# A change to a kernel

A Trainium2 kernel in raw Bass. Each change is traced through the code before it is run; then its result is given, and at the end why.

## The inputs

From the reference program:

~~~python
D_MODEL = 1024
BATCH = 1
SEQ = 256
DEPTH = 2
DEC_BATCH = 1
DEC_SEQ = 256
PAST_LEN = 128
GRID_W = 64
Q_BLOCK = 128
ROPE_THETA = 10000.0
EPS = 1e-6
N_HEADS_A = 8
N_KV_HEADS_A = 2
HEAD_DIM_A = 64
N_HEADS_B = 8
QK_NOPE_DIM = 64
QK_ROPE_DIM = 32
V_DIM_B = 64
Q_LORA = 256
KV_LORA = 128
WIDTH_A = N_HEADS_A * HEAD_DIM_A
WIDTH_B = N_HEADS_B * V_DIM_B
D_MIX = WIDTH_A + WIDTH_B
KV_WIDTH_A = N_KV_HEADS_A * HEAD_DIM_A
D_IN = WIDTH_A + 2 * KV_WIDTH_A + Q_LORA + KV_LORA + QK_ROPE_DIM
D_FF = 2816
CONV_W = 3
N_MOD = 6
kernel_name = "hybrid_gqa_mla_convffn_encoder"
_drawn_inputs = setup_inputs
def setup_inputs(seed: int = 0) -> dict:
    key = jax.random.key(seed)
    ks = jax.random.split(key, 24)
    f32 = jnp.float32
    def nrm(k, shape, scale):
        return jax.random.normal(k, shape, f32) * scale
    def gain(k, shape):
        return 1.0 + 0.02 * jax.random.normal(k, shape, f32)
    return {
        "x_prompt": nrm(ks[0], (BATCH, SEQ, D_MODEL), 1.0),
        "x_sample": nrm(ks[1], (DEC_BATCH, DEC_SEQ, D_MODEL), 1.0),
        "c_prompt": nrm(ks[2], (BATCH, D_MODEL), 1.0),
        "c_sample": nrm(ks[3], (DEC_BATCH, D_MODEL), 1.0),
        "w_ada": nrm(ks[4], (DEPTH, D_MODEL, N_MOD * D_MODEL), 0.02),
        "b_ada": nrm(ks[5], (DEPTH, N_MOD * D_MODEL), 0.01),
        "g_attn": gain(ks[6], (DEPTH, D_MODEL)),
        "w_in": nrm(ks[7], (DEPTH, D_MODEL, D_IN), D_MODEL ** -0.5),
        "g_q_a": gain(ks[8], (DEPTH, HEAD_DIM_A)),
        "g_k_a": gain(ks[9], (DEPTH, HEAD_DIM_A)),
        "g_cq": gain(ks[10], (DEPTH, Q_LORA)),
        "w_uq": nrm(ks[11], (DEPTH, Q_LORA, N_HEADS_B * (QK_NOPE_DIM + QK_ROPE_DIM)), Q_LORA ** -0.5),
        "g_ckv": gain(ks[12], (DEPTH, KV_LORA)),
        "w_ukv": nrm(ks[13], (DEPTH, KV_LORA, N_HEADS_B * (QK_NOPE_DIM + V_DIM_B)), KV_LORA ** -0.5),
        "g_out_a": gain(ks[14], (DEPTH, WIDTH_A)),
        "g_out_b": gain(ks[15], (DEPTH, WIDTH_B)),
        "w_o": nrm(ks[16], (DEPTH, D_MIX, D_MODEL), D_MIX ** -0.5),
        "g_ffn": gain(ks[17], (DEPTH, D_MODEL)),
        "w_up": nrm(ks[18], (DEPTH, D_MODEL, 2 * D_FF), D_MODEL ** -0.5),
        "conv_w": nrm(ks[19], (DEPTH, CONV_W, 2 * D_FF), CONV_W ** -0.5),
        "conv_b": nrm(ks[20], (DEPTH, 2 * D_FF), 0.01),
        "w_down": nrm(ks[21], (DEPTH, D_FF, D_MODEL), D_FF ** -0.5),
        "g_final": gain(ks[22], (D_MODEL,)),
    }
def setup_inputs(seed=0):
    import zlib
    import numpy as np
    out = dict(_drawn_inputs(seed))
    spreads = {}
    factors = {'g_attn': 8.0,
     'g_q_a': 8.0,
     'g_k_a': 8.0,
     'g_cq': 8.0,
     'g_ckv': 6.842,
     'g_out_a': 7.082,
     'g_out_b': 7.209,
     'g_ffn': 5.532,
     'conv_b': 8.0,
     'g_final': 2.821}
    for name, (base, spread) in spreads.items():
        noise = np.random.default_rng([zlib.crc32(name.encode()), seed]).standard_normal(out[name].shape)
        drawn = base * np.exp(spread * noise) if base else spread * noise
        out[name] = __import__('jax').numpy.asarray(drawn.astype(out[name].dtype))
    for name, factor in factors.items():
        out[name] = (out[name] * factor).astype(out[name].dtype)
    return out
~~~

## The kernel

This version passes the check below. Parts that the changes do not touch are left out, as marked.

~~~python
from contextlib import ExitStack
import concourse.bass as bass
import numpy as np
from concourse import mybir
F32 = mybir.dt.float32
F32R = mybir.dt.float32r
ALU = mybir.AluOpType
ACT = mybir.ActivationFunctionType
AX_X = mybir.AxisListType.X
P = 128
D_MODEL = 1024
DEPTH = 2
SEQ = 256
NSEQ = 2
T = NSEQ * SEQ
TT = T // P
KD = D_MODEL // P
# ... lines 18 to 29 left out
FT = D_FF // P
N_MOD = 6
# ... lines 32 to 39 left out
S_CHUNK = [0, KD // 2, KD]
LAT_BANK = (2, 3, 2)
SLOT = 1024
RING = 4
GROUPS = [8, 8, 6]
S_IN = 0
# ... lines 46 to 55 left out
SLOTS = _at
assert sum(GROUPS) == FT
PC_GATTN = 0
PC_GFFN = PC_GATTN + KD
PC_GOUT = PC_GFFN + KD
PC_GCQ = PC_GOUT + KD
PC_GCKV = PC_GCQ + 2
PC_BADA = PC_GCKV + 1
PC_CW = PC_BADA + N_MOD * KD
PC_CB = PC_CW + 3 * 2 * FT
NPC = PC_CB + 2 * FT
SHIFT_A, SCALE_A, GATE_A, SHIFT_F, SCALE_F, GATE_F = range(N_MOD)
PAIRS = [("a", s, (p, p + 4)) for s in range(NSEQ) for p in range(4)]
PAIRS += [("b", s, (h, h + 1)) for s in range(NSEQ) for h in range(0, HEADS, 2)]
# ... lines 70 to 72 left out
def fills_before(j):
    return sum(1 if PAIRS[i][0] == "a" else 2 for i in range(j))
FILLS = fills_before(NP)
QK_BLOCKS = [(0, 0, 8), (1, 8, 2)]
ORDER = [(0, SCALE_A), (0, GATE_A), (0, SHIFT_F), (0, SCALE_F), (0, GATE_F),
# ... lines 78 to 83 stand in the diff
TAIL = KD - 4
N_UPD = TAIL + 2 * (KD - TAIL)
def ada_plan():
    plan = [(("in", 1), 6, 2), (("in", 2), S_UQ, 2)]
    plan += [(("unit", i), S_WO - 1, 1) for i in range(NP + 1)]
    plan += [(("wo", m), S_WO + m, 1) for m in range(1, TAIL)]
# ... lines 90 to 94 left out
    plan = [((0,) + key, at, n) for key, at, n in plan]
    plan += [((1, "unit", i), SLOTS + S_WO - 1, 1) for i in range(1, KD + 1)]
    plan += [((1, "up", 0, i), SLOTS + S_UP[0] + 2 * i, 1) for i in range(GROUPS[0])]
# ... lines 98 to 100 left out
ADA_SLOT_AT = [0] * KD + [at for _, at, n in ADA_PLAN for _ in range(n)]
N_ADA = KD * len(ORDER)
assert len(ADA_SLOT_AT) == N_ADA, len(ADA_SLOT_AT)
AHEAD = 2 * RING
def behind(k):
    at = ADA_SLOT_AT[k - ADA_RING]
    if k < KD + ADA_RING:
        return RING + k - KD
    attention = at - at % SLOTS + S_WO - 1
# ... lines 110 to 115 left out
def plan_banks(L, count):
# ... lines 117 to 137 left out
    for m in range(TAIL):
        take(("wo", m), 4 + m % 2)
    for i in range(N_UPD - TAIL):
        take(("wo_half", i), HALF_BANKS[i % 3])
    for g, n in enumerate(GROUPS):
# ... lines 143 to 145 left out
        for m in range(KD if g < len(GROUPS) - 1 else TAIL):
            take(("down", g, m), 4 + m % 2)
    for i in range(N_UPD - TAIL):
        take(("down_half", i), HALF_BANKS[i % 3])
    return use
# ... lines 151 to 157 stand in the diff
        def sem(name):
            return ctx.enter_context(nc.semaphore(name))
        def put(name, shape, dt=F32, at=None):
            size = 4 * int(np.prod(shape[1:]))
            if at is None:
                at = base[0]
                base[0] += (size + 31) // 32 * 32
            return nc.alloc_sbuf_tensor_at(name, shape, dt, offset=at)
        x = put("x", [P, KD, T])
        at_h = base[0]
        h_hi = put("h_hi", [P, KD, T], F32R)
        h_lo = put("h_lo", [P, KD, T], F32R)
        at_act = base[0]
        a_hi = put("a_hi", [P, 8, T], F32R)
        a_lo = put("a_lo", [P, 8, T], F32R)
        w_raw = put("w_raw", [P, RING, SLOT])
        w_hi = put("w_hi", [P, RING, SLOT], F32R)
        w_lo = put("w_lo", [P, RING, SLOT], F32R)
        ada_raw = put("ada_raw", [P, 4, SLOT])
        c_all = put("c_all", [P, NSEQ, SLOT])
        ada_prod = put("ada_prod", [P, SLOT])
        at_proj = base[0]
        proj = put("proj", [P, TT, D_IN])
        at_o = base[0]
        o_sb = put("o_sb", [P, TT, D_MODEL])
        rstd = put("rstd", [P, TT])
        root = put("root", [P, TT])
        ssum = put("ssum", [P, T])
        mod = put("mod", [P, DEPTH, N_MOD, KD, NSEQ])
        cact = put("cact", [P, KD, NSEQ])
        par = put("par", [P, DEPTH, NPC])
        gqk = put("gqk", [P, DEPTH, 2, HD])
        gfin = put("gfin", [P, KD])
        tab = put("tab", [P, 2, 2 * (HD + ROT)])
        ident = put("ident", [P, P])
        ones = put("ones", [P, P])
        eps = put("eps", [P, 1])
# ... lines 195 to 197 left out
        cg_sg = put("cg_sg", [P, DEPTH, 2, 2, 2, HD])
        st_lat = put("st_lat", [P, 2, 8])
        st_qk = put("st_qk", [P, 2, 40])
        st_o = put("st_o", [P, 2, 8])
        nmx = put("nmx", [P, NP, 4])
# ... lines 203 to 208 stand in the diff
        qb = put("qb", [P, TT, HEADS, QK_B], at=at_h)
        kb = put("kb", [P, TT, HEADS, QK_B], at=at_h + 12288)
        vb = put("vb", [P, TT, HEADS, VW], at=at_h + 24576)
        at_att = at_act + 128
        ct_hi = put("ct_hi", [P, 3, T], F32R, at=at_att)
        ct_lo = put("ct_lo", [P, 3, T], F32R, at=at_att + 6144)
        prob = put("prob", [P, 2, 4, SEQ], at=at_att)
        prob_t = put("prob_t", [P, 2, 2, 2, SEQ], at=at_att + 8192)
        qk_t = put("qk_t", [P, 2, 2, 2, SEQ], at=at_att + 16384)
        ka_t = put("ka_t", [P, T], at=at_att + 24576)
        qb_tmp = put("qb_tmp", [P, TT, HEADS, ROT], at=at_att + 26624)
        shift0 = put("shift0", [P, KD, SLOT], at=at_act)
        junk_o = put("junk_o", [P, 512], at=at_cg)
# ... lines 222 to 228 stand in the diff
        u_sb = put("u_sb", [P, 2, 2, T], at=at_proj)
        sil = put("sil", [P, 2, T], at=at_proj + 8192)
        af = put("af", [P, 2, T], at=at_proj + 12288)
        ps = ctx.enter_context(nc.psum_tensor("ps", [P, 8, 512], F32))
        def qk_stat(r, h0, nh):
# ... lines 234 to 239 left out
            return cg_sg[:, L, 1]
        cos_b = tab[:, 0, 2 * HD:].rearrange("p (e d) -> p e d", e=2)
        sin_b = tab[:, 1, 2 * HD:].rearrange("p (e d) -> p e d", e=2)
        c_landed = sem("c_landed")
        shift0_landed = [sem(f"shift0_landed{k}") for k in range(KD)]
# ... lines 245 to 251 stand in the diff
        tables_ready = sem("tables_ready")
        raw_landed = [sem(f"raw_landed{j}") for j in range(RING)]
        raw_free = sem("raw_free")
        hi_done = sem("hi_done")
        split_done = sem("split_done")
        slot_free = sem("slot_free")
# ... lines 258 to 263 stand in the diff
        free = [sem(f"bank_free{b}") for b in range(8)]
        const_ready = sem("const_ready")
        ssum_ready = sem("ssum_ready")
        sums_full = sem("sums_full")
        roots_full = sem("roots_full")
        rstd_ready = sem("rstd_ready")
        root_ready = sem("root_ready")
# ... lines 271 to 300 left out
        sq_ready = sem("sq_ready")
# ... lines 302 to 324 left out
        def _(sp):
            def load_ada(n_vec, kt):
                sp.wait_ge(ada_used, 8 * n_vec + kt + 1)
                sp.dma_start(ada_raw[:, kt % 4, :], ada_slots[8 * n_vec + kt]).then_inc(ada_landed[kt % 4], 16)
            def load_slot(n):
                j = n % RING
                sp.wait_ge(raw_free, n + 1)
# ... lines 332 to 364 stand in the diff
                load_slot(n)
                for k in range(KD, N_ADA):
                    if ADA_BEHIND[k - KD] == n:
                        load_ada(k // KD, k % KD)
            stores = [(0, 0, 4), (0, 4, 8), (1, 0, 4), (1, 4, 6), (1, 6, 7), (1, 7, 8)]
            for s, k0, k1 in stores:
                c = slice(s * SEQ, (s + 1) * SEQ)
                sp.wait_ge(y_done, KD * s + k1)
                sp.dma_start(y_t[:, k0:k1, c], x[:, k0:k1, c]).then_inc(stored, 16)
            sp.wait_ge(stored, 16 * len(stores))
        @block.gpsimd
        def _(pool):
            nc.gpsimd.memset(ones[:], 1.0)
            nc.gpsimd.memset(eps[:], EPS)
            nc.gpsimd.memset(va[:, :, :, HD:VW], 1.0)
            nc.gpsimd.drain()
            pool.sem_inc(const_ready, 1)
            pool.sem_inc(raw_free, RING)
            pool.wait_ge(c_ready, 1)
            def lo_slot(j, n):
                pool.wait_ge(hi_done, n + 1)
                for q in range(4):
                    c = slice(q * SLOT // 4, (q + 1) * SLOT // 4)
                    nc.gpsimd.tensor_tensor(w_lo[:, j, c], w_raw[:, j, c], w_hi[:, j, c].bitcast(F32), ALU.subtract)
                nc.gpsimd.drain()
                pool.sem_inc(raw_free, 1)
                pool.sem_inc(split_done, 1)
# ... lines 392 to 399 left out
            def head_tables():
# ... lines 401 to 413 left out
                pool.sem_inc(tables_ready, 1)
            for L in range(DEPTH):
# ... lines 416 to 425 left out
                for t in range(TT):
                    for f in range(2):
                        nc.gpsimd.tensor_tensor(rot_view(qb_tmp[:, t], f), rot_view(qb[:, t, :, NOPE:], 1 - f),
                                                rot_view(sin_b[:, t % 2:t % 2 + 1, :], f).broadcast_to(
                                                    [P, HEADS, 2, ROT // 4]), ALU.mult)
                nc.gpsimd.drain()
                for t in range(TT):
                    nc.gpsimd.tensor_tensor(qb[:, t, :, NOPE:], qb[:, t, :, NOPE:],
                                            cos_b[:, t % 2:t % 2 + 1, :].broadcast_to([P, HEADS, ROT]), ALU.mult)
                    nc.gpsimd.memset(vb[:, t, :, HD:VW], 1.0)
                    nc.gpsimd.tensor_copy(kb[:, t, :, NOPE:], kr_rot[:, t:t + 1, :].broadcast_to([P, HEADS, ROT]))
                nc.gpsimd.drain()
                nc.gpsimd.tensor_tensor(qb[:, :, :, NOPE:], qb[:, :, :, NOPE:], qb_tmp[:], ALU.add)
                nc.gpsimd.drain()
                pool.sem_inc(b_ready, 1)
                lo_slots(L * SLOTS + S_WO + 3, L * SLOTS + SLOTS)
        @block.tensor
        def _(pe):
            mm = nc.tensor.matmul
            pe.sem_inc(slot_free, RING - 1)
            def slot(L, s):
                pe.wait_ge(split_done, L * SLOTS + s + 1)
                return (L * SLOTS + s) % RING
            def product(out, stat, mov, first, last, release=0):
                hh = mm(out, stat[0], mov[0], start=first, stop=False)
                hl = mm(out, stat[0], mov[1], start=False, stop=False)
                if release >= 1:
                    hh.then_inc(slot_free, 1)
                if release >= 2:
# ... lines 455 to 469 stand in the diff
                last.then_inc(roots_full, 1)
            def norm_tail(n, half_tile):
                for m in range(TAIL, KD):
                    half_tile(m, 0, int(m == TAIL))
                for m in range(TAIL, KD):
                    half_tile(m, 1, int(m > TAIL))
                    if m == TAIL:
                        norm_sums(n, 0)
                    if m == TAIL + 1:
                        norm_roots(n, 0)
            def latent_transposes(L, i):
                wait_free(pe, L, ("lat", i))
                for t in range(TT):
                    last = nc.tensor.transpose(ps[:, LAT_BANK[i], t * P:t * P + P], proj[:, t, i * P:i * P + P], ident[:])
                last.then_inc(full[LAT_BANK[i]], 1)
            def output_transposes(L, k):
                pe.wait_ge(o_ready, 2 * L + k // 4 + 1)
                wait_free(pe, L, ("ot", k))
                for t in range(TT):
                    last = nc.tensor.transpose(ps[:, k % 4, t * P:t * P + P], o_sb[:, t, k * P:k * P + P], ident[:])
# ... lines 490 to 509 left out
            def half_down(L, m, s, release):
                g = len(GROUPS) - 1
                key = ("down_half", m - TAIL + s * (KD - TAIL))
# ... lines 513 to 519 left out
            def down_tile(L, g, m, ks, release):
# ... lines 521 to 525 left out
                for k in ks:
                    if m == 0:
                        pe.wait_ge(a_ready, L * FT + sum(GROUPS[:g]) + k + 1)
                    last = product(ps[:, bank(key), :], [r[:, j, k * P:k * P + P] for r in (w_hi, w_lo)],
                                   [r[:, k, :] for r in (a_hi, a_lo)], k == 0, k == n - 1, release * int(k == ks[0]))
# ... lines 531 to 536 stand in the diff
                if j >= 2:
                    pe.wait_ge(shift_done, j - 1)
# ... lines 539 to 553 stand in the diff
                    return product(out, [r[:, k, t * P:t * P + P] for r in (h_hi, h_lo)], w, first, last, release)
                if L == 0:
                    for k in range(KD):
                        if k + 2 < KD:
                            shift_tile(k + 2)
# ... lines 559 to 566 left out
                for s in range(NSEQ if L > 0 else 0):
# ... lines 568 to 731 left out
                for g, n in enumerate(GROUPS):
# ... lines 733 to 762 left out
                    with pe.Fori(peeled, n // 2) as it:
                        for e in range(2):
                            for half in range(2):
                                key = ("up", g, e, half)
                                pe.wait_ge(split_done, 4 * it + (L * SLOTS + S_UP[g] + 2 * e + half + 1))
                                wait_free(pe, L, key, it)
                                j = (L * SLOTS + S_UP[g] + 2 * e + half) % RING
# ... lines 770 to 778 left out
                    for m in range(2, KD if g < len(GROUPS) - 1 else TAIL):
                        down_tile(L, g, m, range(n), 1)
                norm_tail(2 * L + 2, lambda m, s, release: half_down(L, m, s, release))
            norm_sums(2 * DEPTH, 1)
            norm_roots(2 * DEPTH, 1)
        @block.scalar
        def _(act):
            A = nc.scalar.activation
            prepared = [0]
            def prepare(func):
                n = prepared[0]
# ... lines 790 to 796 stand in the diff
                L, half = divmod(n, 2)
                sh, sc = (SHIFT_A, SCALE_A) if half == 0 else (SHIFT_F, SCALE_F)
                c = slice(s * SEQ, (s + 1) * SEQ)
                if k0 == 0:
                    act.wait_ge(mod_ready, max(ADA_NUMBER[(L, sc)], ADA_NUMBER[(L, sh)]) + 1)
                for k in range(k0, k1):
                    act.wait_ge(xn_ready, 16 * n + 8 * s + k + 1)
                    A(h_hi[:, k, c], xn[:, k % 4, c], ACT.Identity, bias=mod[:, L, sh, k, s:s + 1]).then_inc(h_hi_ready, 1)
            def square(n, e):
                act.wait_ge(x_upd, N_UPD * (n - 1) + e + 1)
                if N_UPD * (n - 1) + e >= 2:
                    act.wait_ge(sq_q, N_UPD * (n - 1) + e - 1)
                m, c = e, slice(0, T)
                if e >= TAIL:
                    s, m = divmod(e - TAIL, KD - TAIL)
                    m, c = m + TAIL, slice(s * SEQ, (s + 1) * SEQ)
                A(sq_x[:, e % 2, c], x[:, m, c], ACT.Square).then_inc(sq_ready, 1)
            def norm(n, L, s_next):
                root_of_norm(n, 0)
                square(n, N_UPD - 4)
                split_hi(L, s_next)
                square(n, N_UPD - 3)
                if n == 2 * DEPTH:
                    square(n, N_UPD - 2)
                    square(n, N_UPD - 1)
                    root_of_norm(n, 1)
# ... lines 823 to 826 left out
                square(n, N_UPD - 2)
                make_h(n, 0, 3, 4)
                split_hi(L, s_next + 2)
                make_h(n, 0, 4, 5)
                square(n, N_UPD - 1)
                make_h(n, 0, 5, 6)
                split_hi(L, s_next + 3)
                make_h(n, 0, 6, KD)
                root_of_norm(n, 1)
                make_h(n, 1, 0, KD)
            def hi_slot(j, n, landed):
                act.wait_ge(slot_free, n + 1)
                act.wait_ge(raw_landed[j], landed)
                nc.scalar.copy(w_hi[:, j, :], w_raw[:, j, :]).then_inc(hi_done, 1)
            def split_hi(L, s):
                n = L * SLOTS + s
                if n < DEPTH * SLOTS:
                    hi_slot(n % RING, n, 16 * (n // RING + 1))
            def stats(g, t):
                A(junk_o[:], o_sb[:, t, 512 * g:512 * g + 512], ACT.Square, scale=512 ** -0.5,
                  accum_out=st_o[:, 0, 2 * t + g:2 * t + g + 1])
                nc.scalar.drain()
            def group_root(g):
                A(st_o[:, 1, g::2], st_o[:, 0, g::2], ACT.Sqrt, bias=eps[:]).then_inc(o_root, 1)
            def output_hi(L, k):
                wait_full(act, L, ("ot", k))
# ... lines 853 to 876 stand in the diff
                    act.wait_ge(xn_ready, 2 * k + s + 1)
                    A(h_hi[:, k, c], xn[:, k % 4, c], ACT.Identity,
                      bias=mod[:, 0, SHIFT_A, k, s:s + 1]).then_inc(h_hi_ready, 1)
                if k + 1 < KD:
                    take_shift(k + 1)
                if k in (0, 2, 4):
                    split_hi(0, 1 + k // 2)
                if k == 6:
                    split_hi(0, 4)
            for L in range(DEPTH):
                for s in range(4 if L > 0 else 5, 7):
                    split_hi(L, s)
                def root_of_heads(b):
                    _, h0, nh = QK_BLOCKS[b]
                    act.wait_ge(qk_ms, len(QK_BLOCKS) * L + b + 1)
                    A(qk_stat(1, h0, nh), qk_stat(0, h0, nh), ACT.Sqrt, bias=eps[:], scale=1.0 / HD).then_inc(qk_root, 1)
                def latent_hi(i):
                    wait_full(act, L, ("lat", i))
                    A(ct_hi[:, i, :], ps[:, LAT_BANK[i], :], ACT.Identity,
                      scale=par[:, L, PC_GCQ + i:PC_GCQ + i + 1]).then_inc(ct_hi_ready, 1)
                def take_keys_values(b):
                    wait_full(act, L, ("kv", b))
                    kv2 = ps[:, b, :].rearrange("p (t c) -> p t c", t=2)
                    A(sq_k[:, 2 * b:2 * b + 2, :], kv2[:, :, 0:P], ACT.Square).then_inc(qk_sq, 1)
                    nc.scalar.copy(va[:, 2 * b:2 * b + 2, :, 0:HD],
                                   kv2[:, :, P:2 * P].rearrange("p t (g d) -> p t g d", g=2)).then_inc(va_ready, 1)
                for t in range(TT):
                    wait_full(act, L, ("proj", 0, t))
                    A(sq_qk[:, t, :], ps[:, t, :], ACT.Square).then_inc(qk_sq, 1)
# ... lines 906 to 910 left out
                for t in range(TT):
                    wait_full(act, L, ("proj", 1, t))
                    A(junk[:, 0:Q_LORA], ps[:, 4 + t, 0:Q_LORA], ACT.Square, scale=Q_LORA ** -0.5,
                      accum_out=st_lat[:, 0, t:t + 1])
                    nc.scalar.drain()
                    A(junk[:, 0:KV_LORA], ps[:, 4 + t, Q_LORA:Q_LORA + KV_LORA], ACT.Square, scale=KV_LORA ** -0.5,
                      accum_out=st_lat[:, 0, 4 + t:5 + t])
                    nc.scalar.drain()
                A(st_lat[:, 1, :], st_lat[:, 0, :], ACT.Sqrt, bias=eps[:]).then_inc(lat_sq, 1)
# ... lines 920 to 927 left out
                for s in range(2):
                    for t in range(TT):
                        wait_full(act, L, ("uq", s, t))
                        A(qb[:, t, 4 * s:4 * s + 4, :], ps[:, 4 + t, 0:4 * QK_B].rearrange("p (h d) -> p h d", h=4),
                          ACT.Identity, scale=QK_B ** -0.5).then_inc(free[4 + t], 1)
# ... lines 933 to 946 left out
                act.sem_inc(free[7], 1)
                act.sem_inc(ka_ready, 1)
                def take_fill(j, part):
# ... lines 950 to 958 left out
                    act.sem_inc(qt_ready, 1)
                for i in range(-1, NP + 1):
# ... lines 961 to 979 left out
                    if 0 <= i < NP:
                        act.wait_ge(max_ready, NP * L + i + 1)
                        for c in range(4):
                            A(prob[:, i % 2, c, :], ps[:, S_BANK[i % 2] + c // 2, (c % 2) * SEQ:(c % 2 + 1) * SEQ],
                              ACT.Exp, bias=nmx[:, i, c:c + 1]).then_inc(exp_ready, 1)
# ... lines 985 to 1009 left out
                for g, n in enumerate(GROUPS):
                    first = sum(GROUPS[:g])
                    with act.Fori(0, n // 2) as it:
                        for e in range(2):
                            tile = L * FT + first + e
                            for half in range(2):
# ... lines 1016 to 1018 left out
                                A(u_sb[:, e, half, :], ps[:, bank(key), :], ACT.Identity,
                                  bias=par[:, L, bass.ds(ft + PC_CB, 1)],
                                  scale=par[:, L, bass.ds(ft + (PC_CW + 2 * FT), 1)]).then_inc(mid_tap, 1)
                            act.wait_ge(taps_done, 2 * it + (tile + 1))
                            A(sil[:, e, :], u_sb[:, e, 1, :], ACT.Silu).then_inc(sil_ready, 1)
                            act.wait_ge(af_ready, 2 * it + (tile + 1))
                            nc.scalar.copy(a_hi[:, bass.ds(2 * it + e, 1), :], af[:, e:e + 1, :]).then_inc(a_hi_ready, 1)
# ... lines 1026 to 1042 left out
        def _(dve):
# ... lines 1044 to 1049 left out
            def ada_slot(n, j):
                dve.wait_ge(ada_landed[j % 4], 16 * (2 * n + j // 4 + 1))
# ... lines 1052 to 1056 left out
                dve.sem_inc(ada_used, 1)
# ... lines 1058 to 1065 left out
            def ada_half_slot(n, q):
# ... lines 1067 to 1070 left out
                dve.wait_ge(ada_landed[q % 4], 16 * (2 * n + q // 4 + 1))
                for t in range(2):
                    for s in range(NSEQ):
                        V.scalar_tensor_tensor(out=ada_prod[:, 512 * s:512 * s + 512],
                                               in0=ada_raw[:, q % 4, 512 * t:512 * t + 512], scalar=1.0,
                                               in1=ps[:, 6 + s, :], op0=ALU.mult, op1=ALU.mult,
                                               accum_out=part[:, half, 2 * (q % 4) + t, s:s + 1])
                    V.drain()
                dve.sem_inc(ada_used, 1)
# ... lines 1080 to 1083 left out
            def finish(L, v, total):
                m = mod[:, L, v, :, :]
                bias = par[:, L, PC_BADA + v * KD:PC_BADA + (v + 1) * KD]
# ... lines 1087 to 1095 left out
                dve.sem_inc(mod_ready, 1)
            def root_inverse(n, s):
                dve.wait_ge(root_ready, 2 * n + s + 1)
                V.reciprocal(rstd[:, 2 * s:2 * s + 2], root[:, 2 * s:2 * s + 2]).then_inc(rstd_ready, 1)
            def scaled(n, s, k):
# ... lines 1101 to 1104 left out
                V.scalar_tensor_tensor(out=xn[:, k % 4, c], in0=x[:, k, c],
                                       scalar=mod[:, L, (SCALE_A, SCALE_F)[half], k, s:s + 1],
                                       in1=ps[:, 6 + s, 0:SEQ], op0=ALU.mult, op1=ALU.mult).then_inc(xn_ready, 1)
            def residual(n, s, k):
# ... lines 1109 to 1111 left out
                V.scalar_tensor_tensor(out=h_lo[:, k, c], in0=xn[:, k % 4, c],
                                       scalar=mod[:, L, (SHIFT_A, SHIFT_F)[half], k, s:s + 1],
                                       in1=h_hi[:, k, c].bitcast(F32), op0=ALU.add, op1=ALU.subtract).then_inc(h_ready, 1)
# ... lines 1115 to 1120 left out
            def norm(n, key, half_key, gate, between):
# ... lines 1122 to 1125 left out
                def first(k0, k1):
# ... lines 1127 to 1142 left out
                dve.sem_inc(ssum_ready, 1)
# ... lines 1144 to 1157 left out
                dve.sem_inc(ssum_ready, 1)
# ... lines 1159 to 1166 left out
            def final(s, k0, k1):
                c = slice(s * SEQ, (s + 1) * SEQ)
                if k0 == 0:
                    dve.wait_ge(roots_full, 4 * DEPTH + s + 1)
                    dve.wait_ge(loaded, 16 * N_LOADS)
                for k in range(k0, k1):
                    V.scalar_tensor_tensor(out=x[:, k, c], in0=x[:, k, c], scalar=gfin[:, k:k + 1], in1=ps[:, 6 + s, 0:SEQ],
                                           op0=ALU.mult, op1=ALU.mult).then_inc(y_done, 1)
            def normalise_group(L, g):
                dve.wait_ge(o_root, 2 * L + g + 1)
                V.reciprocal(st_o[:, 0, g::2], st_o[:, 1, g::2])
                V.drain()
                for t in range(TT):
                    o = o_sb[:, t, 512 * g:512 * g + 512]
                    V.tensor_scalar(o, o, st_o[:, 0, 2 * t + g:2 * t + g + 1], None, ALU.mult)
                V.drain()
                dve.sem_inc(o_ready, 1)
            def output_lo(L, k):
                dve.wait_ge(ot_hi_ready, KD * L + k + 1)
                V.scalar_tensor_tensor(out=h_lo[:, k, :], in0=ps[:, k % 4, :],
                                       scalar=par[:, L, PC_GOUT + k:PC_GOUT + k + 1],
                                       in1=h_hi[:, k, :].bitcast(F32), op0=ALU.mult, op1=ALU.subtract)
                V.drain()
# ... lines 1190 to 1198 stand in the diff
                V.drain()
                dve.sem_inc(sq_q, 1)
            def update_half(L, key, m, v, s):
                wait_full(dve, L, key)
                c = slice(s * SEQ, (s + 1) * SEQ)
                V.scalar_tensor_tensor(out=x[:, m, c], in0=ps[:, bank(key), c], scalar=mod[:, L, v, m, s:s + 1],
                                       in1=x[:, m, c], op0=ALU.mult, op1=ALU.add)
                V.drain()
                dve.sem_inc(free[bank(key)], 1)
                dve.sem_inc(x_upd, 1)
            def update_x(L, key, k, v, plus=0, done=True):
                wait_full(dve, L, key, plus)
                for s in range(NSEQ):
                    c = slice(s * SEQ, (s + 1) * SEQ)
                    if type(k) is int:
                        xs, gate = x[:, k, c], mod[:, L, v, k, s:s + 1]
                    else:
                        xs, gate = x[:, bass.ds(k, 1), c], mod[:, L, v, bass.ds(k, 1), s]
                    V.scalar_tensor_tensor(out=xs, in0=ps[:, bank(key), c], scalar=gate, in1=xs,
                                           op0=ALU.mult, op1=ALU.add)
                V.drain()
# ... lines 1220 to 1262 stand in the diff
                    V.scalar_tensor_tensor(out=h_lo[:, k, c], in0=xn[:, k % 4, c], scalar=mod[:, 0, SHIFT_A, k, s:s + 1],
                                           in1=h_hi[:, k, c].bitcast(F32), op0=ALU.add,
                                           op1=ALU.subtract).then_inc(h_ready, 1)
            dve.sem_inc(mod_ready, 1)
            dve.wait_ge(tables_ready, 1)
            for L in range(DEPTH):
                def latent_lo(i):
                    dve.wait_ge(ct_hi_ready, 3 * L + i + 1)
                    V.scalar_tensor_tensor(out=ct_lo[:, i, :], in0=ps[:, LAT_BANK[i], :],
                                           scalar=par[:, L, PC_GCQ + i:PC_GCQ + i + 1],
                                           in1=ct_hi[:, i, :].bitcast(F32), op0=ALU.mult, op1=ALU.subtract)
                    V.drain()
                    dve.sem_inc(free[LAT_BANK[i]], 1)
                    dve.sem_inc(ct_ready, 1)
# ... lines 1277 to 1280 left out
                def rotate(b):
# ... lines 1282 to 1301 left out
                    dve.sem_inc(qk_ms, 1)
                    for t in range(TT):
                        V.tensor_tensor(head_tile(b, t), head_tile(b, t), rope_tmp[:, t, 0:nh * HD], ALU.add)
                def scale_heads(b):
# ... lines 1306 to 1315 left out
                    dve.sem_inc(qk_ready, 1)
# ... lines 1317 to 1319 left out
                for t in range(TT):
                    dve.sem_inc(free[t], 1)
# ... lines 1322 to 1332 left out
                dve.sem_inc(lat_ready, 1)
# ... lines 1334 to 1342 left out
                for t in range(TT):
                    dve.sem_inc(free[4 + t], 1)
                V.tensor_tensor(kr_rot[:], kr_rot[:], kr_tmp[:], ALU.add).then_inc(kr_ready, 1)
# ... lines 1346 to 1349 left out
                for b in range(2):
                    dve.sem_inc(free[b], 1)
                latent_lo(2)
                ada_at(L, ("in", 2))
                for i in range(NP + 2):
# ... lines 1355 to 1359 left out
                    if 0 <= i - 2 < NP:
# ... lines 1361 to 1372 left out
                        dve.sem_inc(o_done, 1)
# ... lines 1374 to 1388 left out
                for g, n in enumerate(GROUPS):
                    first = sum(GROUPS[:g])
                    def tile(i, quad):
                        e = i % 2
                        at = 4 * quad + (first + i)
                        for half in range(2):
                            key = ("up", g, i, half)
                            b = bank(key)
                            dve.wait_ge(mid_tap, 8 * quad + (2 * (L * FT + first + i) + half + 1))
# ... lines 1398 to 1405 left out
                            dve.sem_inc(free[b], 1)
                        dve.sem_inc(taps_done, 1)
                        dve.wait_ge(sil_ready, 4 * quad + (L * FT + first + i + 1))
                        V.tensor_tensor(af[:, e, :], sil[:, e, :], u_sb[:, e, 0, :], ALU.mult)
                        V.drain()
                        dve.sem_inc(af_ready, 1)
                        dve.wait_ge(a_hi_ready, 4 * quad + (L * FT + first + i + 1))
# ... lines 1413 to 1427 left out
def _tables():
    out = []
    for d in (HD, ROT):
        q = d // 4
        t = np.arange(SEQ)
        pos = np.stack([t // GRID_W, t % GRID_W], -1).astype(np.float32)
        inv = np.float32(THETA) ** (-np.arange(q, dtype=np.float32) / np.float32(q))
        ang = (pos[:, :, None] * inv).astype(np.float32)
        c, s = np.cos(ang), np.sin(ang)
        cos = np.stack([c, c], 2).reshape(2, P, d).transpose(1, 0, 2).reshape(P, 2 * d)
        sin = np.stack([-s, s], 2).reshape(2, P, d).transpose(1, 0, 2).reshape(P, 2 * d)
        out.append(np.stack([cos, sin], 1))
    return np.ascontiguousarray(np.concatenate(out, -1), np.float32)
def _columns(v, n):
    return np.moveaxis(v.reshape(*v.shape[:-1], n, P), -1, 0)
def _pack(inp):
    f = {k: np.asarray(v) for k, v in inp.items()}
    xs = np.concatenate([f["x_prompt"].reshape(SEQ, D_MODEL), f["x_sample"].reshape(SEQ, D_MODEL)], 0)
# ... lines 1446 to 1460 stand in the diff
    order = []
    base_cq = wa + 2 * kva
    order += list(range(base_cq, base_cq + Q_LORA + KV_LORA + ROT))
    for p in range(4):
# ... lines 1465 to 1468 left out
    for c, (col, width, n) in enumerate(CHUNKS):
        v = w_in[:, :, col:col + width].reshape(DEPTH, KD // n, n, P, width).transpose(0, 1, 3, 2, 4)
        at = S_IN + S_CHUNK[c]
        slots[:, at:at + KD // n, :, 0:n * width] = v.reshape(DEPTH, KD // n, P, n * width)
    width = 4 * QK_B
    v = f["w_uq"].reshape(DEPTH, 2, P, 2, width).transpose(0, 3, 2, 1, 4)
    slots[:, S_UQ:S_UQ + 2, :, 0:2 * width] = v.reshape(DEPTH, 2, P, 2 * width)
    v = f["w_ukv"].reshape(DEPTH, P, HEADS, 2, HD).transpose(0, 1, 3, 2, 4)
    slots[:, S_UKV] = v.reshape(DEPTH, P, SLOT)
    def by_column_tile(w, k):
        n = w.shape[2] // P
        return w.reshape(DEPTH, k, P, n, P).transpose(0, 3, 2, 1, 4).reshape(DEPTH, n, P, k * P)
    slots[:, S_WO:S_WO + KD] = by_column_tile(f["w_o"], KD)
    up = by_column_tile(f["w_up"], KD)
    first = 0
    for g, n in enumerate(GROUPS):
        s = S_UP[g]
        slots[:, s:s + 2 * n:2] = up[:, first:first + n]
        slots[:, s + 1:s + 2 * n:2] = up[:, FT + first:FT + first + n]
        s = S_DOWN[g]
        slots[:, s:s + KD, :, 0:n * P] = by_column_tile(f["w_down"][:, first * P:(first + n) * P], n)
        first += n
    par = [_columns(f["g_attn"], KD), _columns(f["g_ffn"], KD),
           _columns(f["g_out_a"], KD // 2), _columns(f["g_out_b"], KD // 2),
           _columns(f["g_cq"], 2), _columns(f["g_ckv"], 1), _columns(f["b_ada"], N_MOD * KD),
# ... lines 1494 to 1500 stand in the diff
    }
    return {k: np.ascontiguousarray(v) for k, v in ins.items()}
def kernel(**inputs):
    import concourse.bacc as bacc
# ... lines 1505 to 1508 left out
    y = nc.dram_tensor("y_t", (P, KD, T), F32, kind="ExternalOutput").ap()
    encoder_kernel(nc, *args, y)
    r = run_bass_kernel_spmd(nc, [arrays], core_ids=[0])
    y = np.asarray(r.results[0]["y_t"]).transpose(2, 1, 0).reshape(NSEQ, SEQ, D_MODEL)
    return y[0:1], y[1:2]
~~~

## The check

Each version is built for the chip and then run in the instruction-level simulator with its race detector on. The run must end, and the outputs must be finite and agree with the reference within bounds. A version can fail by a data race, a semaphore race, a deadlock, NaN or inf, wrong values, a read of memory that it has not written, or a refusal by the build. The simulator fills memory that was never written with NaN and refuses most reads of bytes that still belong to an earlier tile.

## Change 1, to the kernel above

~~~diff
--- before.py
+++ after.py
@@ -78,6 +78,7 @@
          (1, SHIFT_A), (1, SCALE_A), (1, GATE_A), (1, SCALE_F), (1, SHIFT_F), (1, GATE_F)]
 ADA_NUMBER = {v: n for n, v in enumerate(ORDER)}
 ADA_RING = 4
+SCALES_PE = 2
 HALVED = (4, 5, 6, 7, 8, 10)
 def ada_half(n, q):
     return (n + q // 4) % 2
@@ -151,7 +152,7 @@
 HALF_BANKS = (4, 5, 2)
 USES = [0] * 8
 USE = [plan_banks(L, USES) for L in range(DEPTH)]
-def encoder_kernel(nc, x_t, c_t, c_rows, w_slots, shift_slots, ada_slots, params, g_qk, g_fin, tables, ident_d, y_t):
+def encoder_kernel(nc, x_t, x_rows, c_t, c_rows, w_slots, shift_slots, ada_slots, params, g_qk, g_fin, tables, ident_d, y_t):
     ctx = ExitStack()
     with ctx:
         base = [16512]
@@ -203,6 +204,7 @@
         rin = put("rin", [P, NP, 4])
         va = put("va", [P, TT, KV_HEADS, VW])
         scale1 = put("scale1", [P, KD])
+        scale1_g = put("scale1_g", [P, SCALES_PE])
         part = put("part", [P, 2, KD, NSEQ])
         unread = put("unread", [P, 6 * DEPTH + 1])
         assert base[0] <= nc.sbuf_usable_end, base[0]
@@ -222,7 +224,8 @@
         xn = put("xn", [P, 4, T], at=at_o)
         sq_x = put("sq_x", [P, 2, T], at=at_o + 10240)
         junk = put("junk", [P, 512], at=at_o)
-        sq_first = put("sq_first", [P, KD, T], at=at_proj)
+        x_tok = put("x_tok", [P, TT, D_MODEL], at=at_proj)
+        c_row = ada_prod[0:NSEQ, :]
         sq_qk = put("sq_qk", [P, TT, HEADS * HD], at=at_o)
         rope_tmp = put("rope_tmp", [P, TT, HEADS * HD], at=at_o + 8192)
         sq_k = proj[:, :, C_V:C_V + P]
@@ -245,7 +248,10 @@
         shift_full = sem("shift_full")
         shift_done = sem("shift_done")
         par_landed = sem("par_landed")
-        x_landed = [sem(f"x_landed{k}") for k in range(2)]
+        x_landed = [sem(f"x_landed{q}") for q in range(KD // 2)]
+        rows_landed = [sem(f"rows_landed{t}") for t in range(TT)]
+        row_ready = sem("row_ready")
+        rows_full = sem("rows_full")
         ident_landed = sem("ident_landed")
         loaded = sem("loaded")
         tables_landed = sem("tables_landed")
@@ -258,6 +264,7 @@
         ada_landed = [sem(f"ada_landed{j}") for j in range(4)]
         ada_used = sem("ada_used")
         mod_ready = sem("mod_ready")
+        scale1_ready = sem("scale1_ready")
         c_ready = sem("c_ready")
         c_rows_ready = sem("c_rows_ready")
         full = [sem(f"bank_full{b}") for b in range(8)]
@@ -332,33 +339,45 @@
                 sp.dma_start(w_raw[:, j, :], w_slots[n]).then_inc(raw_landed[j], 16)
             def load_shift(k):
                 sp.dma_start(shift0[:, k, :], shift_slots[k]).then_inc(shift0_landed[k], 16)
+            def load_x(q):
+                sp.dma_start(x[:, 2 * q:2 * q + 2, :], x_t[:, 2 * q:2 * q + 2, :]).then_inc(x_landed[q], 16)
+            def load_rows(t):
+                sp.dma_start(x_tok[:, t, :], x_rows[:, t, :]).then_inc(rows_landed[t], 16)
             sp.dma_start(cact[:], c_t).then_inc(c_landed, 16)
-            sp.dma_start(c_all[:], c_rows).then_inc(c_landed, 16)
+            sp.dma_start(c_row, c_rows).then_inc(c_landed, 16)
+            sp.dma_start(ident[:], ident_d).then_inc(ident_landed, 16)
+            load_rows(0)
+            load_rows(1)
+            load_ada(0, 2)
+            load_rows(2)
+            load_rows(3)
+            load_shift(0)
+            load_ada(0, 0)
             sp.dma_start(par[:], params).then_inc(par_landed, 16)
-            load_ada(0, 0)
-            load_ada(0, 1)
-            for half in range(2):
-                sp.dma_start(x[:, 4 * half:4 * half + 4, :], x_t[:, 4 * half:4 * half + 4, :]).then_inc(x_landed[half], 16)
-            sp.dma_start(ident[:], ident_d).then_inc(ident_landed, 16)
-            load_ada(0, 2)
-            load_shift(0)
             load_slot(0)
+            load_x(0)
             load_ada(0, 3)
             load_shift(1)
+            load_ada(0, 1)
+            load_x(1)
+            load_slot(1)
+            sp.wait_ge(shift_full, 1)
+            load_ada(0, 4)
             load_shift(2)
-            load_slot(1)
+            load_x(2)
+            load_shift(3)
+            load_x(3)
+            sp.wait_ge(shift_full, 2)
+            load_ada(0, 5)
+            load_slot(2)
+            load_shift(4)
             sp.dma_start(gqk[:], g_qk).then_inc(tables_landed, 16)
             sp.dma_start(tab[:], tables).then_inc(tables_landed, 16)
-            load_ada(0, 4)
-            load_shift(3)
-            load_shift(4)
-            load_slot(2)
-            load_ada(0, 5)
+            load_ada(0, 6)
             load_shift(5)
-            load_ada(0, 6)
-            load_shift(6)
             load_slot(3)
             load_ada(0, 7)
+            load_shift(6)
             load_shift(7)
             sp.dma_start(gfin[:], g_fin).then_inc(loaded, 16)
             for n in range(RING, DEPTH * SLOTS):
@@ -455,15 +474,13 @@
                     hl.then_inc(slot_free, 1)
                 return mm(out, stat[1], mov[0], start=False, stop=last)
             def norm_sums(n, s):
-                pe.wait_ge(ssum_ready, 2 * n + s + 1)
+                pe.wait_ge(ssum_ready, 2 * (n - 1) + s + 1)
                 for t in range(2):
                     last = mm(ps[:, 6 + s, SEQ + t:SEQ + t + 1], ssum[:, (2 * s + t) * P:(2 * s + t + 1) * P], ones[:, 0:1],
                               start=True, stop=True)
                 last.then_inc(sums_full, 1)
             def norm_roots(n, s):
                 pe.wait_ge(rstd_ready, 2 * n + s + 1)
-                if n == 0:
-                    pe.wait_ge(ident_landed, 16)
                 for t in range(2):
                     last = mm(ps[:, 6 + s, t * P:t * P + P], rstd[:, 2 * s + t:2 * s + t + 1].broadcast_to([P, P]), ident[:],
                               start=True, stop=True)
@@ -531,6 +548,13 @@
                 if n - 1 in ks:
                     last.then_inc(full[bank(key)], 1)
             pe.wait_ge(const_ready, 1)
+            pe.wait_ge(ident_landed, 16)
+            pe.wait_ge(row_ready, 1)
+            for s in range(NSEQ):
+                for half in range(2):
+                    last = mm(ps[:, 2 * s + half, :], ident[0:NSEQ, s:s + 1].broadcast_to([NSEQ, P]),
+                              c_row[:, 512 * half:512 * half + 512], start=True, stop=True)
+                last.then_inc(rows_full, 1)
             pe.wait_ge(c_ready, 1)
             def shift_tile(j):
                 pe.wait_ge(shift0_landed[j], 16)
@@ -539,15 +563,19 @@
                 for k in range(KD):
                     last = mm(ps[:, 4 + j % 2, 0:NSEQ], shift0[:, j, k * P:k * P + P], cact[:, k, :], start=(k == 0),
                               stop=(k == KD - 1))
+                if j < SCALES_PE:
+                    pe.wait_ge(ada_landed[j], 16)
+                    for k in range(KD):
+                        last = mm(ps[:, 4 + j % 2, NSEQ:2 * NSEQ], ada_raw[:, j, k * P:k * P + P], cact[:, k, :],
+                                  start=(k == 0), stop=(k == KD - 1))
                 last.then_inc(shift_full, 1)
             for L in range(DEPTH):
                 if L == 0:
                     shift_tile(0)
                     for s in range(NSEQ):
-                        norm_sums(0, s)
-                    for s in range(NSEQ):
                         norm_roots(0, s)
                     shift_tile(1)
+                    pe.wait_ge(c_rows_ready, NSEQ)
                 def part(c, j, k, t, out, first, last, release=0):
                     _, width, n = CHUNKS[c]
                     w = [r[:, j, k % n * width:(k % n + 1) * width] for r in (w_hi, w_lo)]
@@ -790,7 +818,7 @@
                 prepared[0] += 1
                 A(unread[:, n:n + 1], eps[:], func)
             def root_of_norm(n, s):
-                act.wait_ge(sums_full, 2 * n + s + 1)
+                act.wait_ge(sums_full, 2 * (n - 1) + s + 1)
                 A(root[:, 2 * s:2 * s + 2], ps[:, 6 + s, SEQ:SEQ + 2], ACT.Sqrt, bias=eps[:],
                   scale=1.0 / D_MODEL).then_inc(root_ready, 1)
             def make_h(n, s, k0, k1):
@@ -853,24 +881,31 @@
                 A(h_hi[:, k, :], ps[:, k % 4, :], ACT.Identity,
                   scale=par[:, L, PC_GOUT + k:PC_GOUT + k + 1]).then_inc(ot_hi_ready, 1)
             act.wait_ge(c_landed, 32)
-            A(c_all[:], c_all[:], ACT.Silu).then_inc(c_rows_ready, 1)
+            A(c_row, c_row, ACT.Silu).then_inc(row_ready, 1)
             A(cact[:], cact[:], ACT.Silu).then_inc(c_ready, 1)
+            for s in range(NSEQ):
+                act.wait_ge(rows_full, s + 1)
+                nc.scalar.copy(c_all[:, s, :].rearrange("p (b c) -> p b c", b=2), ps[:, 2 * s:2 * s + 2, :]
+                               ).then_inc(c_rows_ready, 1)
             act.wait_ge(const_ready, 1)
-            for k in range(KD):
-                act.wait_ge(x_landed[k // 4], 16)
-                A(sq_first[:, k, :], x[:, k, :], ACT.Square).then_inc(sq_ready, 1)
-            prepare(ACT.Sqrt)
+            for t in range(TT):
+                act.wait_ge(rows_landed[t], 16)
+                A(x_tok[:, t, :], x_tok[:, t, :], ACT.Square, accum_out=st_o[:, 0, t:t + 1])
+                nc.scalar.drain()
+            A(root[:], st_o[:, 0, 0:TT], ACT.Sqrt, bias=eps[:], scale=1.0 / D_MODEL).then_inc(root_ready, 2)
             def take_shift(j):
                 act.wait_ge(shift_full, j + 1)
                 A(mod[:, 0, SHIFT_A, j, :], ps[:, 4 + j % 2, 0:NSEQ], ACT.Identity,
                   bias=par[:, 0, PC_BADA + SHIFT_A * KD + j:PC_BADA + SHIFT_A * KD + j + 1])
+                if j < SCALES_PE:
+                    A(mod[:, 0, SCALE_A, j, :], ps[:, 4 + j % 2, NSEQ:2 * NSEQ], ACT.Identity,
+                      scale=par[:, 0, PC_GATTN + j:PC_GATTN + j + 1], bias=scale1_g[:, j:j + 1])
                 nc.scalar.drain()
                 act.sem_inc(shift_done, 1)
+            split_hi(0, 0)
             act.wait_ge(par_landed, 16)
+            act.wait_ge(scale1_ready, 1)
             take_shift(0)
-            for s in range(NSEQ):
-                root_of_norm(0, s)
-            split_hi(0, 0)
             for k in range(KD):
                 for s in range(NSEQ):
                     c = slice(s * SEQ, (s + 1) * SEQ)
@@ -1190,9 +1225,9 @@
                 dve.sem_inc(free[k % 4], 1)
                 dve.sem_inc(ot_ready, 1)
             def add_square(n, e):
-                dve.wait_ge(sq_ready, (KD + N_UPD * (n - 1) if n > 0 else 0) + e + 1)
+                dve.wait_ge(sq_ready, N_UPD * (n - 1) + e + 1)
                 c = slice(0, T)
-                if n > 0 and e >= TAIL:
+                if e >= TAIL:
                     s = (e - TAIL) // (KD - TAIL)
                     c = slice(s * SEQ, (s + 1) * SEQ)
                 V.tensor_tensor(ssum[:, c], ssum[:, c], sq_x[:, e % 2, c], ALU.add)
@@ -1220,43 +1255,45 @@
                 dve.sem_inc(free[bank(key)], 1)
                 if done:
                     dve.sem_inc(x_upd, 1)
-            dve.sem_inc(ada_used, 4)
-            dve.wait_ge(par_landed, 16)
-            V.tensor_scalar(scale1[:], par[:, 0, PC_BADA + SCALE_A * KD:PC_BADA + (SCALE_A + 1) * KD], 1.0, None, ALU.add)
-            V.drain()
-            def scale_tile(k):
+            dve.sem_inc(ada_used, 4 + SCALES_PE)
+            def scale_sums(k):
                 dve.wait_ge(ada_landed[k % 4], 16 * (k // 4 + 1))
                 for s in range(NSEQ):
+                    if k == SCALES_PE:
+                        dve.wait_ge(c_rows_ready, s + 1)
                     V.scalar_tensor_tensor(out=ada_prod[:], in0=ada_raw[:, k % 4, :], scalar=1.0, in1=c_all[:, s, :],
                                            op0=ALU.mult, op1=ALU.mult, accum_out=part[:, 0, k, s:s + 1])
                     V.drain()
                 dve.sem_inc(ada_used, 1)
+            def scale_end(k):
                 V.tensor_scalar(mod[:, 0, SCALE_A, k, :], part[:, 0, k, :], scale1[:, k:k + 1],
                                 par[:, 0, PC_GATTN + k:PC_GATTN + k + 1], ALU.add, ALU.mult)
                 V.drain()
-            dve.wait_ge(c_rows_ready, 1)
-            scale_tile(0)
-            scale_tile(1)
-            for k in range(1, KD):
-                dve.wait_ge(sq_ready, k + 1)
-                V.tensor_tensor(ssum[:], sq_first[:, 0, :] if k == 1 else ssum[:], sq_first[:, k, :], ALU.add)
-                V.drain()
-            dve.sem_inc(ssum_ready, 2)
-            scale_tile(2)
+            def scale_tile(k):
+                scale_sums(k)
+                scale_end(k)
+            scale_sums(SCALES_PE)
             for s in range(NSEQ):
                 root_inverse(0, s)
-            scale_tile(3)
+            dve.wait_ge(par_landed, 16)
+            V.tensor_scalar(scale1[:], par[:, 0, PC_BADA + SCALE_A * KD:PC_BADA + (SCALE_A + 1) * KD], 1.0, None, ALU.add)
+            V.drain()
+            V.tensor_tensor(scale1_g[:], scale1[:, 0:SCALES_PE], par[:, 0, PC_GATTN:PC_GATTN + SCALES_PE], ALU.mult
+                            ).then_inc(scale1_ready, 1)
+            scale_end(SCALES_PE)
             for s in range(NSEQ):
                 dve.wait_ge(roots_full, s + 1)
             for k in range(KD):
+                if k % 2 == 0:
+                    dve.wait_ge(x_landed[k // 2], 16)
+                if k < SCALES_PE:
+                    dve.wait_ge(shift_done, k + 1)
                 for s in range(NSEQ):
                     c = slice(s * SEQ, (s + 1) * SEQ)
                     V.scalar_tensor_tensor(out=xn[:, k % 4, c], in0=x[:, k, c], scalar=mod[:, 0, SCALE_A, k, s:s + 1],
                                            in1=ps[:, 6 + s, 0:SEQ], op0=ALU.mult, op1=ALU.mult).then_inc(xn_ready, 1)
-                if k in (1, 3):
-                    scale_tile(RING + k // 2)
-                if k in (5, 6):
-                    scale_tile(k + 1)
+                if 1 <= k < KD - SCALES_PE:
+                    scale_tile(k + SCALES_PE)
                 for s in range(NSEQ):
                     c = slice(s * SEQ, (s + 1) * SEQ)
                     dve.wait_ge(h_hi_ready, 2 * k + s + 1)
@@ -1446,15 +1483,17 @@
     x_t = xs.T.reshape(KD, P, T).transpose(1, 0, 2)
     cs = np.concatenate([f["c_prompt"], f["c_sample"]], 0)
     c_t = cs.reshape(NSEQ, KD, P).transpose(2, 1, 0)
-    c_rows = np.broadcast_to(cs.reshape(1, NSEQ, D_MODEL), (P, NSEQ, D_MODEL))
-    shift = f["w_ada"][0].reshape(KD, P, N_MOD, KD, P)[:, :, SHIFT_A].transpose(2, 1, 0, 3).reshape(KD, P, SLOT)
+    x_rows = xs.reshape(TT, P, D_MODEL).transpose(1, 0, 2)
+    first = f["w_ada"][0].reshape(KD, P, N_MOD, KD, P).transpose(2, 3, 1, 0, 4).reshape(N_MOD, KD, P, SLOT)
+    shift = first[SHIFT_A]
     ada = f["w_ada"].reshape(DEPTH, D_MODEL, N_MOD, KD, P).transpose(0, 2, 3, 4, 1)
     ada = ada[[L for L, _ in ORDER], [v for _, v in ORDER]]
     halved = ada.reshape(-1, KD // 2, 2, P, 2, SLOT // 2).transpose(0, 4, 1, 3, 2, 5).copy()
     for n in HALVED:
         for q in range(KD):
             ada[n, q] = halved[n, ada_half(n, q), q % 4].reshape(P, SLOT)
-    ada = ada.reshape(-1, P, SLOT)
+    ada = ada.reshape(-1, P, SLOT).copy()
+    ada[0:SCALES_PE] = first[SCALE_A, 0:SCALES_PE]
     slots = np.zeros((DEPTH, SLOTS, P, SLOT), np.float32)
     w_in = f["w_in"]
     wa, kva = HEADS * HD, KV_HEADS * HD
@@ -1494,7 +1533,7 @@
            _columns(f["conv_w"], 2 * FT).reshape(P, DEPTH, 6 * FT), _columns(f["conv_b"], 2 * FT)]
     gqk = np.stack([f["g_q_a"], f["g_k_a"]], 1)
     ins = {
-        "x_t": x_t, "c_t": c_t, "c_rows": c_rows, "w_slots": slots.reshape(DEPTH * SLOTS, P, SLOT),
+        "x_t": x_t, "x_rows": x_rows, "c_t": c_t, "c_rows": cs, "w_slots": slots.reshape(DEPTH * SLOTS, P, SLOT),
         "shift_slots": shift, "ada_slots": ada,
         "params": np.concatenate(par, -1), "g_qk": np.broadcast_to(gqk, (P, *gqk.shape)),
         "g_fin": _columns(f["g_final"], KD), "tables": _tables(), "ident": np.eye(P, dtype=np.float32),
~~~

### Trace

1. Hunks in order.
- `SCALES_PE = 2` is added; the signature gains `x_rows`.
- `scale1_g` [128,2] is a new SBUF tensor.
- `sq_first` is replaced by `x_tok` at `at_proj`; `c_row = ada_prod[0:NSEQ, :]` is an alias of `ada_prod`.
- Semaphores: four `x_landed`, four `rows_landed`, `row_ready`, `rows_full`, `scale1_ready`.
- SP: the load order changes, with two new waits on `shift_full`.
- PE: `norm_sums` counts are rebased; an `ident` × `c_row` broadcast goes into banks 0 to 3; scale tiles 0 and 1 go into banks 4 and 5, columns 2:4.
- ACT: copies `c_all` from PSUM, squares `x_tok` with an accumulator, makes mod scale 0 and 1.
- DVE: `add_square` is rebased; the scale work becomes `scale_sums`/`scale_end`.
- Host: `x_rows`, `c_rows = cs`, and `ada[0:2]` in stationary layout.

2. Arguments. The signature reads `x_t, x_rows, c_t, c_rows`, and the `ins` dict has the same order. `c_rows` is now (2, 1024) and `c_row` is [2, 1024], so shapes agree. `x_rows` is [128, 4, 1024], matching `x_tok`. The growth is one 32-byte unit for `scale1_g`.

3. Are the broadcast values right? Output is `lhsT.T @ rhs`, with `ident[0:2, s:s+1]` broadcast to [2,128] and `c_row[:, 512*half:...]` of [2,512]. Each output row is row s of `c_row`; each output is 512 fp32, one bank. Banks 0,1 hold s=0 and banks 2,3 hold s=1. ACT copies `ps[:, 2*s:2*s+2, :]` into 1024 columns of `c_all`. PE later reuses banks 0 to 3 only after `pe.wait_ge(c_rows_ready, NSEQ)`. Values and PSUM reuse hold.

4. Does `ada_used` still count? DVE starts it at 6. `load_ada(0,4)` needs 5 and `load_ada(0,5)` needs 6, both met at once, so slots 0 and 1 are guarded instead by `sp.wait_ge(shift_full, 1)` and `(shift_full, 2)`, whose increments sit on the last matmul after the `ada_raw[:, j]` reads. `load_ada(0,6)` needs 7, given by `scale_sums(2)`; `load_ada(0,7)` needs 8, given by `scale_tile(3)` at k=1. Tiles 2 to 7 add 6, giving 12 in total, equal to the old 4+8. Closed.

5. Could SP, PE, ACT and DVE lock? PE tile 0 needs shift0, ada 0, `row_ready` and `c_ready`, all issued before SP's first `shift_full` wait. PE `norm_roots(0,s)` needs `rstd_ready`, hence `root_ready`, hence the four `rows_landed`, and DVE passes `scale_sums(2)` on ada 2, issued early. Tile 1 needs shift 1 and ada 1, issued before that wait as well. ACT's `split_hi(0,0)` uses slot 0, also issued before it. DVE k=1 waits `shift_done` 2, and ACT reaches `take_shift(1)` after k=0's `xn_ready`. At k=5 DVE needs ada 7, whose count was met at k=1. No cycle appears.

6. Rebased counts. The first norm no longer increments `ssum_ready`, `sums_full` or `sq_ready`. `norm_sums` and `root_of_norm` use 2*(n-1)+s+1, and `add_square` uses N_UPD*(n-1)+e+1, so n=1 begins at 1. `root_ready` still gains 2 in norm 0 through `then_inc(root_ready, 2)`, so 2*n+s+1 stays valid.

7. Scale tiles on PE. Group two in bank 4 opens with `start=True`. The Trainium skill's PSUM page says this clears the written bits, not data, over the bank; group one has already finished, so columns 0:2 keep their sums. ACT computes gain × sum + `scale1_g`, with `scale1_g` = (bias+1) × gain, equal to `scale_end`'s form. `scale1_ready` orders its read, and DVE waits `shift_done` k+1 before reading mod 0 and 1. Closed.

8. The token squares. ACT writes `x_tok` in place and sums into `st_o[:, 0, t]`, with a drain after each. Column t holds tokens 128t to 128t+127, which matches `root[:, 2*s:2*s+2]`. `x_tok` takes 16 KiB, as `sq_first` did. Closed.

9. The alias `c_row`: who writes `ada_prod` next? DMA fills rows 0:2; ACT applies Silu in place and signals `row_ready`; PE reads it in four matmuls. DVE's first writer is `scale_sums(2)`: `V.scalar_tensor_tensor(out=ada_prod[:], ...)`, covering all 128 partitions and all 1024 columns, including `c_row`'s bytes. Does it wait for all four PE reads?

10. The chain by hand. PE, s=0: two matmuls read `c_row`, and the second brings `rows_full` to 1. PE, s=1: two more matmuls read `c_row` (both rows, since the contraction spans `[0:NSEQ]`), and then `rows_full` is 2. ACT, s=0: waits `rows_full` 1, copies banks 0,1, and sets `c_rows_ready` to 1. DVE, k=2, s=0: waits `ada_landed[2]` 16 and `dve.wait_ge(c_rows_ready, 1)`, then writes `ada_prod[:]`. The wait for 2 comes only with DVE's s=1 pass.

11. Does another wait cover it? `ada_landed[2]` comes from `load_ada(0, 2)`, which waits only `ada_used` 3, incremented by DVE itself. Before it DVE prints only the `sem_inc`; the omitted DVE lines lie among the helper definitions. ACT's copy for s=0 depends on `rows_full` 1 alone. So the s=1 matmuls' reads of partitions 0:2 and DVE's write have no edge between them. The skill's overview describes each engine as its own instruction stream, synchronised only through semaphores, so PE's program order does not help DVE.

12. Can they meet in time? The ACT copy of 1024 columns takes roughly 1 µs, while PE has two 512-column fp32 matmuls to run. A late ada 2 transfer may hide the overlap, but ordering is still absent and a race detector needs only that. If they did overlap, `c_all[:, 1]` would take product values.

13. Weighing. Counts, deadlock, bank use and arithmetic close. The fault left is the write-after-read on `ada_prod[0:2]`: `c_rows_ready` ≥ 1 frees the buffer after only half of its PE reads. It is unordered on every schedule and occurs near the start, before any output. The forecast is a reported data race between PE's s=1 broadcast matmuls and DVE's first `scale_sums`.

Verdict before the run: it fails with a data race (chance of passing: 7 in 100).

### Result

The version failed with a data race.

~~~text
RaceCondition: Single-core race (core 0)
WRITE(ada_prod_59) without proper synchronization with prior op READ(ada_prod_59) which is PE instruction #3, but this WRITE is only synchronized with PE instructions through #2.
Prior Instruction I-1013 :  PE Matmult out=[dt.float32@ps_set+1024:[[4096, 128], [1, 512]]] in=[dt.float32@ada_prod_59_set:[[1024, 2], [1, 512]], dt.float32@ident_71_set+1:[[128, 2], [0, 128]]] start_tensor_calc=True stop_tensor_calc=True tile_size=(32, 128) tile_position=(0, 0) 
Current Instruction I-8697 : DVE TensorScalarPtr wait:S[c_rows_ready]>=1 out=[dt.float32@ada_prod_59_set:[[1024, 128], [1, 1024]], dt.float32@part_85_set+4:[[32, 128], [1, 1]]] in=[dt.float32@ada_raw_57_set+2048:[[4096, 128], [1, 1024]], 1, dt.float32@c_all_58_set:[[2048, 128], [1, 1024]]] op0=AluOpType.mult reverse0=False op1=AluOpType.mult reverse1=False apply_transpose=False is_tensor_scalar_addr=False is_scalar_tensor_tensor=True is_tensor_tensor_scan=False negate_second_output=False 
~~~

## Trying a fix

Steps 9 to 11 found it: in the message PE instruction #3 (I-1013) writes `ps` from +1024, bank 2, so it is the first s=1 broadcast, while I-8697 holds only `c_rows_ready` >= 1, which covers PE through #2. The first write needs `NSEQ`.

~~~diff
--- before.py
+++ after.py
@@ -1261,5 +1261,5 @@
                 for s in range(NSEQ):
                     if k == SCALES_PE:
-                        dve.wait_ge(c_rows_ready, s + 1)
+                        dve.wait_ge(c_rows_ready, NSEQ)
                     V.scalar_tensor_tensor(out=ada_prod[:], in0=ada_raw[:, k % 4, :], scalar=1.0, in1=c_all[:, s, :],
                                            op0=ALU.mult, op1=ALU.mult, accum_out=part[:, 0, k, s:s + 1])
~~~

`c_rows_ready` reaches 2 only after ACT has waited for `rows_full` 2, which the fourth broadcast matmul raises, so all four reads of `c_row` come before DVE's first write of `ada_prod`. ACT's two copies need nothing from DVE, so the larger count closes no cycle. No counter total or space changes. What remains is a second fault that the early race hid, perhaps in the reordered loads, the in-place squares or a left-out line. Chance of passing: 88 in 100.

The patched version passed the check.

The pass confirms that the patched version runs to its end with no race reported and outputs within bounds; it was not run on a chip. The patch cures the fault. It gives up the overlap of DVE's first product with the s=1 broadcasts and ACT's s=1 copy. The wait for that copy is more than the buffer needs: `rows_full` at `NSEQ`, awaited by DVE before its first write, would also cover the reads.

## Why change 1 failed

The rule that decides the case is the one on the Trainium skill's overview page: the engines run in parallel and are ordered only through semaphores. A count that frees a buffer has to cover each read of it. In the kernel before the change no printed PE instruction read `ada_prod`, and `c_all` was filled by DMA and put through Silu in place. A chip could be harmed too: products could reach `c_all[:, 1]`.

The trace in hindsight. The forecast was right, and the run confirmed the pair of accesses that it named. Steps 9 to 11 decided it, and they hold.

Step 11 rested partly on left-out DVE lines, placed "among the helper definitions". The message settles that doubt with "only synchronized with PE instructions through #2".

The recounts agree: `ada_used` starts at 6 and gains 6, `load_ada(0, 2)` needs 3, and `x_tok` takes 16 KiB. The closures of steps 5 to 8 agree with the pass of the patched version, which differs from the failing one only in the count that DVE awaits before its s=0 pass.

To carry over. When a new operand is aliased onto another engine's scratch buffer, check that the wait before the scratch's first write counts every read of the alias, not just the reads behind the data that the writer itself consumes.
